# A change to a kernel

A Trainium2 kernel in Tile. Each change is traced through the code before it is run; then its result is given, and at the end why.

## The inputs

From the reference program:

~~~python
D_MODEL = 1024
BATCH = 1
SEQ = 1024
DEPTH = 1
MLA_HEADS = 8
QK_NOPE = 64
QK_ROPE = 32
V_HEAD = 64
Q_LORA = 256
KV_LORA = 128
ROPE_THETA = 10000.0
Q_BLOCK = 128
MLA_WIDTH = MLA_HEADS * V_HEAD
RWKV_HEADS = 8
RWKV_HEAD = 64
RWKV_WIDTH = RWKV_HEADS * RWKV_HEAD
DECAY_LORA = 64
A_LORA = 64
GATE_LORA = 128
GN_EPS = 64e-5
N_BRANCHES = 2
MIX_WIDTH = MLA_WIDTH + RWKV_WIDTH
FFN_HIDDEN = 2816
CONV_WIDTH = 3
NORM_EPS = 1e-6
MLA_COLS = Q_LORA + KV_LORA + QK_ROPE
RWKV_COLS = 3 * RWKV_WIDTH + A_LORA + 2 * DECAY_LORA + 2 * GATE_LORA
GATE_COLS = N_BRANCHES * D_MODEL
IN_COLS = MLA_COLS + RWKV_COLS + GATE_COLS
N_MIXERS = 4
D_FF = 4 * D_MODEL
RMS_EPS = 1e-6
CONV_KERNEL = 31
SHORT_CONV = 3
FOX_HEADS = 16
FOX_HEAD_DIM = D_MODEL // FOX_HEADS
GLA_HEADS = 4
GLA_DK = D_MODEL // 2
GLA_DV = D_MODEL
GLA_DK_HEAD = GLA_DK // GLA_HEADS
GLA_DV_HEAD = GLA_DV // GLA_HEADS
GLA_GATE_RANK = 16
GLA_TAU = 16.0
GLA_CHUNK = 64
_drawn_inputs = setup_inputs
def setup_inputs(seed=0):
    out = dict(first_inputs(seed))
    for name, value in second_inputs(seed + 1).items():
        if name != "x":
            out[name + "_2"] = value
    return out
def setup_inputs(seed=0):
    import zlib
    import numpy as np
    out = dict(_drawn_inputs(seed))
    spreads = {}
    factors = {'b_gate': 3.178,
     'q_a_norm_g': 8.0,
     'kv_a_norm_g': 8.0,
     'qn_norm_g': 8.0,
     'qr_norm_g': 8.0,
     'kn_norm_g': 8.0,
     'kr_norm_g': 8.0,
     'w2': 64.0,
     'a0': 14.144,
     'ln_x_b': 30.069,
     'ffn_conv_b': 19.98,
     'a_b_in_2': 67.212,
     'a_conv_b_2': 59.531,
     'a_ln_b_2': 86.914,
     'a_b_out_2': 60.801,
     'a2': 3.703,
     'k_k': 24.317,
     'k_a': 8.0,
     'r_k': 4.833,
     'ln_x_g': 8.0,
     'norm_ffn_g': 5.502,
     'mix_norm_2': 26.4,
     'mlp_norm_2': 3.738,
     'a_ln_g_2': 32.294}
    for name, (base, spread) in spreads.items():
        noise = np.random.default_rng([zlib.crc32(name.encode()), seed]).standard_normal(out[name].shape)
        drawn = base * np.exp(spread * noise) if base else spread * noise
        out[name] = __import__('jax').numpy.asarray(drawn.astype(out[name].dtype))
    for name, factor in factors.items():
        out[name] = (out[name] * factor).astype(out[name].dtype)
    return out
~~~

## The kernel

This version passes the check below. Parts that the changes do not touch are left out, as marked.

~~~python
import math
from itertools import zip_longest
import numpy as np
import concourse.bass as bass
import concourse.tile as tile
from concourse import mybir
F32 = mybir.dt.float32
F32R = mybir.dt.float32r
BF16 = mybir.dt.bfloat16
I32 = mybir.dt.int32
AF = mybir.ActivationFunctionType
ALU = mybir.AluOpType
AX = mybir.AxisListType
PSUM = bass.MemoryType.PSUM
DRAM = bass.MemoryType.DRAM
S = 1024
D = 1024
NF = 22
NM = 32
TAPS = 31
NAT = 2
# ... lines 22 to 27 stand in the diff
_n = 0
for _name, _w in [
    ("g_mix", 8), ("g_ffn", 8), ("g_mix2", 8), ("g_mlp", 8), ("b_gate", 16), ("q_a", 2), ("kv_a", 1),
    ("qn", 1), ("kn", 1), ("mup", 16), ("mun", 16), ("a0", 4), ("k_k", 4), ("k_a", 4), ("r_k", 4),
    ("fw", 66), ("fb", 22), ("ab_in", 16), ("cw", 248), ("cb", 8), ("al_g", 8), ("al_b", 8),
]:
    PAR[_name] = (_n, _w)
    _n += _w
NPAR = _n
CON = {"ident": 0, "trif": 128, "trib": 256, "maskf": 384, "maskb": 512, "bones": 640, "invf": 768, "rev": 784}
NCON = 912
BRO = {"qr": (0, 32), "kr": (32, 32), "lng": (64, 512), "lnb": (576, 512)}
NBRO = 1088
def bc(ap, shape):
    return ap.to_broadcast(shape)
class Builder:
    def __init__(self, tc, d):
        self.tc = tc
        self.nc = tc.nc
        self.d = d
    def pool(self, name, bufs=1, space=None):
        kw = {"name": name, "bufs": bufs, "reuse_waits": "tile"}
        if space is not None:
            kw["space"] = space
            if space == DRAM:
                kw.pop("reuse_waits")
        return self.tc.tile_pool(**kw)
    def par(self, name, i=0, p0=0, p1=128):
        o, _ = PAR[name]
        return self.par_t[p0:p1, o + i:o + i + 1]
    def con(self, name, w=128):
        o = CON[name]
        return self.con_t[:, o:o + w]
    def act(self, out, in_, func=AF.Copy, scale=1.0, bias=None, accum=None):
        kw = {}
        if bias is not None:
            kw["bias"] = bias
        if accum is not None:
            kw["accum_out"] = accum
        self.nc.scalar.activation(out=out, in_=in_, func=func, scale=scale, **kw)
    def consts(self):
        nc, d = self.nc, self.d
        cp = self.cp
        self.con_t = cp.tile([128, NCON], F32, name="con_t")
        nc.sync.dma_start(out=self.con_t, in_=d["con"])
        self.par_t = cp.tile([128, NPAR], F32, name="par_t")
        nc.sync.dma_start(out=self.par_t, in_=d["par"])
        self.eps = cp.tile([128, 2], F32, name="eps")
        nc.vector.memset(self.eps[:, 0:1], 1e-6)
        nc.vector.memset(self.eps[:, 1:2], 64e-5)
# ... lines 78 to 90 stand in the diff
        mm(ps, lh, rh, start=first, stop=False)
        mm(ps, lh, rl, start=False, stop=False)
        mm(ps, ll, rh, start=False, stop=last)
    def lin_cm(self, ps, hl, acts, half, k0=0, w0=0):
        n = len(acts)
        for k in range(n):
            a = acts[k][half]
            c = (w0 + k) * 128
            self.mm3(ps, hl[:, 0, c:c + 128], hl[:, 1, c:c + 128], a[:, 0, :], a[:, 1, :], k == 0, k == n - 1)
    def lin_tm(self, ps, hls, acts, i, c0, w):
        n = len(acts)
        half, j = divmod(i, 4)
        t = slice(j * 128, (j + 1) * 128)
        for k in range(n):
            a = acts[k][half]
# ... lines 106 to 116 stand in the diff
                                           op0=ALU.mult, op1=ALU.subtract)
    def rsqrt(self, tp, v, scale, eps, shape, tag, eng=None, op=ALU.add):
        eng = eng or self.nc.vector
        a, b, r = [tp.tile(shape, F32, name=tag + n, tag=tag + n, bufs=2) for n in "abr"]
        eng.tensor_scalar(out=a, in0=v, scalar1=scale, scalar2=eps, op0=ALU.mult, op1=op)
        i = lambda t: t.bitcast(I32)
        eng.tensor_scalar(out=i(r), in0=i(a), scalar1=-0.5, scalar2=float(0x5F375A86), op0=ALU.mult, op1=ALU.add)
        for _ in range(3):
            eng.tensor_tensor(out=b, in0=r, in1=r, op=ALU.mult)
            eng.tensor_tensor(out=b, in0=b, in1=a, op=ALU.mult)
            eng.tensor_scalar(out=b, in0=b, scalar1=-0.5, scalar2=1.5, op0=ALU.mult, op1=ALU.add)
            eng.tensor_tensor(out=r, in0=r, in1=b, op=ALU.mult)
        return r
    def norm(self, xs, gname, actp, tmp, tag="act", bufs=4):
        nc = self.nc
        acts = [[None, None] for _ in range(8)]
        for half in range(2):
            xn = []
            for j in range(4):
                x = xs(4 * half + j) if callable(xs) else xs[4 * half + j]
                junk = tmp.tile([128, 1024], BF16, name="junk", tag="junk", bufs=1)
                ss = tmp.tile([128, 1], F32, name="ss", tag="ss", bufs=4)
                self.act(junk, x, AF.Square, accum=ss)
                r = self.rsqrt(tmp, ss, 1.0 / D, 1e-6, [128, 1], "nr")
                t = tmp.tile([128, 1056], F32, name="t4", tag="t4", bufs=bufs)[:, :1024]
                nc.vector.tensor_scalar(out=t, in0=x, scalar1=r, scalar2=None, op0=ALU.mult)
                xn.append(t)
            for k in range(8):
                ps = self.ps.tile([128, 512], F32, name="ps", tag="ps")
                for j in range(4):
                    nc.tensor.transpose(ps[:, j * 128:(j + 1) * 128], xn[j][:, k * 128:(k + 1) * 128], self.ident)
                a = actp.tile([128, 2, 512], F32R, name="act", tag=tag)
                self.split(ps, a, self.par(gname, k))
                acts[k][half] = a
        return acts
    def phase_in(self):
        nc, d = self.nc, self.d
        with self.pool("inact", 16) as actp, self.pool("intmp") as tmp, \
                self.pool("inps", 4, PSUM) as self.ps, self.pool("raw", 2) as self.wraw:
            al = tmp.tile([128, 16], F32, name="al")
            self.al = al
            o, _ = PAR["mup"]
            nc.vector.tensor_tensor(out=al, in0=self.par_t[:, o:o + 16], in1=self.par_t[:, o + 16:o + 32], op=ALU.add)
            nc.vector.tensor_scalar(out=al, in0=al, scalar1=-1.0, scalar2=1.0, op0=ALU.mult, op1=ALU.add)
            self.alo = tmp.tile([128, 1024], F32, name="alo")
            with self.pool("whl", 4) as self.whl, self.pool("prep") as tp:
                self.t4 = lambda: tp.tile([128, 1056], F32, name="t4", tag="t4", bufs=6)
                big = []
                def xs(i):
                    if i % 3 == 0:
                        big.append(tp.tile([128, 3072], F32, name="xl", tag="qk", bufs=2))
# ... lines 168 to 170 left out
                self.acts = self.norm(xs, "g_mix", actp, tp, bufs=6)
                work = self.mla_work(tp)
                for _ in self.in_first(tp):
                    next(work, None)
                for _ in work:
                    pass
            with self.pool("whl", 3) as self.whl, self.pool("strm") as tp:
                self.t4 = lambda: tp.tile([128, 1056], F32, name="t4", tag="t4", bufs=9)
                self.in_streams(tp)
    def in_tile(self, m):
        nc = self.nc
        hl = self.weight(self.d["w_r"][m])
        cp = self.t4()
        nc.gpsimd.memset(cp[:, 0:1], 0.0)
        nc.gpsimd.memset(cp[:, 1025:1026], 0.0)
        for half in range(2):
            ps = self.ps.tile([128, 512], F32, name="ps", tag="ps")
            self.lin_cm(ps, hl, self.acts, half)
            self.act(cp[:, 1 + 512 * half:513 + 512 * half], ps)
        u = self.t4()[:, :1024]
        nc.vector.tensor_scalar(out=u, in0=cp[:, 1:1025], scalar1=self.al[:, m:m + 1], scalar2=None, op0=ALU.mult)
        nc.vector.scalar_tensor_tensor(out=u, in0=cp[:, 0:1024], scalar=self.par("mup", m), in1=u,
                                       op0=ALU.mult, op1=ALU.add)
        nc.vector.scalar_tensor_tensor(out=u, in0=cp[:, 2:1026], scalar=self.par("mun", m), in1=u,
                                       op0=ALU.mult, op1=ALU.add)
# ... lines 196 to 198 left out
    def in_first(self, tp):
        nc, d = self.nc, self.d
        bank = self.bank
        for dr in range(2):
# ... lines 203 to 211 left out
            for i in range(8):
                c = slice(i * 128, i * 128 + 128)
                ps = bank()
                nc.tensor.matmul(ps, u[:, c], w2, start=True, stop=True)
                sg = tp.tile([128, 512], F32, name="sg", tag="t2", bufs=4)
                self.act(sg, ps, AF.Sigmoid)
                ps = bank()
                for p in range(4):
                    nc.tensor.matmul(ps[:, p * 128:p * 128 + 128], sg[:, p * 128:p * 128 + 128], tri, start=True, stop=True)
# ... lines 221 to 224 left out
        for dr in range(2):
            u = self.in_tile(14 + dr)
            self.act(u, u, AF.Sigmoid)
# ... lines 228 to 232 left out
    def in_gate(self, m):
        hl = self.weight(self.d["w_g"][m])
        g = self.t4()[:, :1024]
        for half in range(2):
            ps = self.ps.tile([128, 512], F32, name="ps", tag="ps")
            self.lin_cm(ps, hl, self.acts, half)
            self.act(g[:, half * 512:half * 512 + 512], ps, AF.Sigmoid, bias=self.par("b_gate", m))
        self.nc.sync.dma_start(out=self.gates[m], in_=g)
    def in_streams(self, tp):
        rk = self.in_rk(0)
        m = 8
        for p in range(4):
# ... lines 245 to 252 left out
            for _ in range((1, 1, 2, 4)[p]):
# ... lines 254 to 258 left out
    def in_keys(self, tp, p, r, k):
        nc, d = self.nc, self.d
        tt, ts, stt = nc.vector.tensor_tensor, nc.vector.tensor_scalar, nc.vector.scalar_tensor_tensor
        bank = self.bank
        sel = self.con("bones")[:, 0:128:64]
        hs = lambda t, j: t[:, j * 512:j * 512 + 512]
        t4 = lambda: self.t4()[:, :1024]
        a2 = tp.tile([128, 128], F32, name="a2", tag="a2", bufs=1)
        nc.sync.dma_start(out=a2[64:128], in_=d["a2"][:, p * 128:p * 128 + 128])
        A = t4()
        for j in range(2):
            ps = bank()
            nc.tensor.matmul(ps, a2[64:128], hs(self.alo, j)[64:128], start=True, stop=True)
            self.act(hs(A, j), ps, AF.Sigmoid, bias=self.par("a0", p))
        kk = t4()
        self.act(kk, k, AF.Square, scale=self.par("k_k", p))
        ps = bank()
        for i in range(8):
            nc.tensor.matmul(ps[:, 2 * i:2 * i + 2], kk[:, i * 128:(i + 1) * 128], sel, start=True, stop=True)
        rs = self.rsqrt(tp, ps[:, 0:16], 1.0, 1e-24, [128, 16], "kr", op=ALU.max)
        for j in range(2):
            ps = bank(4, 128)
            for i in range(4):
                for h in range(2):
                    c = 8 * j + 2 * i + h
                    nc.tensor.matmul(ps[h * 64:h * 64 + 64, i], bc(rs[:, c:c + 1], [128, 64]), self.ident, start=True, stop=True)
# ... lines 285 to 287 left out
        ts(out=km, in0=A, scalar1=1.0, scalar2=self.par("k_a", p), op0=ALU.subtract, op1=ALU.mult)
        stt(out=km, in0=km, scalar=1.0, in1=k, op0=ALU.add, op1=ALU.mult)
        tt(out=A, in0=kk, in1=A, op=ALU.mult)
        rk = k
        stt(out=rk, in0=r, scalar=self.par("r_k", p), in1=km, op0=ALU.mult, op1=ALU.mult)
        ps = bank()
# ... lines 294 to 297 left out
    def in_pair(self, tp, p, r, kk, bv, km):
        nc = self.nc
        tt, stt = nc.vector.tensor_tensor, nc.vector.scalar_tensor_tensor
        pool = nc.gpsimd
        hb = lambda h: slice(h * 64, h * 64 + 64)
        for dr in range(2):
            step = -1 if dr else 1
            aa = tp.tile([128, 16, 64], F32, name="aa", tag="aa", bufs=2)
            for c0 in (0, 8):
                ch = lambda t: t[:, c0 * 64:c0 * 64 + 512].rearrange("p (c t) -> p c t", t=64)
                rows = slice(15 - c0, None if c0 else 7, -1) if dr else slice(c0, c0 + 8)
# ... lines 309 to 342 left out
    def in_value(self, p):
# ... lines 344 to 347 left out
        for dr in range(2):
            step = -1 if dr else 1
# ... lines 350 to 365 left out
    def in_inv(self, tp, p):
        nc = self.nc
        tt = nc.vector.tensor_tensor
# ... lines 369 to 371 left out
        pr = tp.tile([128, 256], F32, name="pr", tag="pr")
# ... lines 373 to 418 left out
        for half in range(2):
# ... lines 420 to 463 left out
        eng.tensor_tensor(out=t1, in0=w[0], in1=w[1], op=ALU.subtract)
        eng.tensor_tensor(out=t2, in0=w[2], in1=w[3], op=ALU.add)
# ... lines 466 to 470 left out
        eng.tensor_tensor(out=t1, in0=w[0], in1=w[1], op=ALU.subtract)
        eng.tensor_tensor(out=t2, in0=w[2], in1=w[3], op=ALU.add)
    def mla_prep(self, tp, cm, half):
        nc = self.nc
        tt = nc.vector.tensor_tensor
# ... lines 476 to 480 left out
        for j, (a, n) in enumerate(parts):
            ss = tp.tile([128, 4], F32, name="ss3", tag="ss3", bufs=2)
            for i in range(0, 4, 2):
                sq = tp.tile([128, 512], F32, name="sqq", tag="t2", bufs=4)[:, :2 * n].rearrange("p (i e) -> p i e", e=n)
                self.act(sq, cm[:, i:i + 2, a:a + n], AF.Square)
                nc.vector.tensor_reduce(out=ss[:, i:i + 2], in_=sq, axis=AX.X, op=ALU.add)
            rs = self.rsqrt(tp, ss, 1.0 / n, 1e-6, [128, 4], "cr")
            tt(out=cm[:, :, a:a + n], in0=cm[:, :, a:a + n], in1=bc(rs[:, :, None], [128, 4, n]), op=ALU.mult)
        kr = cm[:, :, 384:416]
        o, _ = BRO["kr"]
        tt(out=kr, in0=kr, in1=bc(bro[:, None, o:o + 32], [128, 4, 32]), op=ALU.mult)
        self.rope(nc.vector, kr, cos, sin, tp, 4)
        yield
        acts = []
# ... lines 495 to 507 left out
        for i in range(4):
# ... lines 509 to 521 left out
            for j, (t, a, n) in enumerate(((q, 0, 64), (q, 64, 32), (k, 0, 64))):
                sq = tp.tile([128, 512], F32, name="sqq", tag="t2", bufs=4)[:, :8 * n].rearrange("p (h e) -> p h e", e=n)
# ... lines 524 to 526 left out
        rs = self.rsqrt(tp, qss, 1.0, 1e-6, [128, 4, 8, 3], "qr")
        o, _ = BRO["qr"]
        for i in range(4):
            for j, (t, a, n) in enumerate(((q, 0, 64), (q, 64, 32), (k, 0, 64))):
                eng = nc.gpsimd if n == 32 else nc.vector
# ... lines 532 to 558 left out
    def attn_load(self, h, ap):
        nc = self.nc
        raw = lambda: ap.tile([128, 512], F32, name="lq", tag="lq", bufs=2)
# ... lines 562 to 574 left out
    def attn_sums(self, h, ap, pp):
        nc = self.nc
        tt = nc.vector.tensor_tensor
# ... lines 578 to 591 left out
        tt(out=mn, in0=nm[:, :, 0], in1=nm[:, :, 1], op=ALU.min)
        tt(out=w, in0=bc(mn[:, :, None], [128, 8, 2]), in1=nm, op=ALU.subtract)
        self.act(w, w, AF.Exp)
        tt(out=w, in0=w, in1=es, op=ALU.mult)
        sm = ap.tile([128, 8], F32, name="sm", tag="sm", bufs=2)
        tt(out=sm, in0=w[:, :, 0], in1=w[:, :, 1], op=ALU.add)
        self.act(sm, sm, AF.Ln)
        tt(out=sm, in0=mn, in1=sm, op=ALU.subtract)
        ps = pp.tile([128, 512], F32, name="as", tag="as", bufs=NAS)
# ... lines 601 to 603 left out
        tt(out=ls[:, 1], in0=ps[0:8, 0:128], in1=ls[:, 0].bitcast(F32), op=ALU.subtract)
        for j in range(2):
            nc.sync.dma_start(out=qT[96:97, j, :].bitcast(F32), in_=ls[:, j].bitcast(F32))
    def attn_out(self, h, v, ap, pp):
        nc = self.nc
        tt = nc.vector.tensor_tensor
        qT, kT = self.qk[h % 2]
        for half in range(2):
            c = slice(half * 512, half * 512 + 512)
            acc = pp.tile([128, 512], F32, name="acc", tag="acc", bufs=1)
# ... lines 614 to 655 left out
    def rw_prep(self, g, rp, tp):
        nc = self.nc
        tt = nc.vector.tensor_tensor
        hb = lambda h: slice(h * 64, h * 64 + 64)
        bank = lambda *s: self.rpp.tile([128] + list(s), F32, name="sm", tag="sm", bufs=NSM)
        T = lambda n: rp.tile([128, 2, 2, 4, 64], F32, name=n, tag=n, bufs=2)
        def load(t, src, q=slice(None)):
# ... lines 663 to 692 left out
    def rw_scan(self, g, tp, Z, lh, ab, bkt, tb):
        nc = self.nc
        pp = self.rpp
        tt = nc.vector.tensor_tensor
# ... lines 697 to 705 left out
        for i in range(2):
# ... lines 707 to 721 left out
            if g < 7 or i == 0:
# ... lines 723 to 725 left out
                tt(out=zt, in0=px, in1=zs, op=ALU.add)
                pb = bc(self.pe[:, :, 2 * g + i, :, None], [128, 2, 4, 64])
                if i == 0:
                    for h in range(2):
                        (tt if h else pool.tensor_tensor)(out=Z[h][hb(h), 1], in0=zt[hb(h)], in1=pb[hb(h)], op=ALU.mult)
# ... lines 731 to 737 left out
    def rw_out(self, od, tiles, g, tp, bank):
        nc = self.nc
        tt = nc.vector.tensor_tensor
        pool = nc.gpsimd
        sm = tp.tile([128, 2, 8], F32, name="gs", tag="gs", bufs=2)
        va = tp.tile([128, 2, 8], F32, name="va", tag="va", bufs=2)
        for dr in range(2):
            nc.vector.tensor_reduce(out=sm[:, dr], in_=od[dr], axis=AX.X, op=ALU.add)
            pool.tensor_scalar(out=sm[:, dr], in0=sm[:, dr], scalar1=1.0 / 64, scalar2=None, op0=ALU.mult)
            tt(out=od[dr], in0=od[dr], in1=bc(sm[:, dr, :, None], [128, 8, 64]), op=ALU.subtract)
            s2 = tp.tile([128, 8, 64], F32, name="s2", tag="s2")
            self.act(s2, od[dr], AF.Square)
            nc.vector.tensor_reduce(out=va[:, dr], in_=s2, axis=AX.X, op=ALU.add)
        rs = self.rsqrt(tp, va, 1.0 / 64, 64e-5, [128, 2, 8], "gr", pool)
        for dr in range(2):
            rows = slice(tiles[dr] * 128, tiles[dr] * 128 + 128)
            tt(out=od[dr], in0=od[dr], in1=bc(rs[:, dr, :, None], [128, 8, 64]), op=ALU.mult)
            y = od[dr].rearrange("p h e -> p (h e)")
            o, _ = BRO["lng"]
            tt(out=y, in0=y, in1=self.bro[:, o:o + 512], op=ALU.mult)
            vn = tp.tile([128, 8, 64], F32, name="vn", tag="vn")
            nc.sync.dma_start(out=vn.rearrange("p h e -> p (h e)"), in_=self.vt[rows, :])
            pool.tensor_tensor(out=vn, in0=vn, in1=bc(self.bon[:, tiles[dr], :, None], [128, 8, 64]), op=ALU.mult)
            o, _ = BRO["lnb"]
            tt(out=y, in0=y, in1=self.bro[:, o:o + 512], op=ALU.add)
            tt(out=od[dr], in0=od[dr], in1=vn, op=ALU.add)
            gl = tp.tile([128, 128], F32, name="gl", tag="gl")
            nc.sync.dma_start(out=gl, in_=self.dglo[dr][:, rows])
            pg = bank(512)
            nc.tensor.matmul(pg, gl, self.g2[:, dr], start=True, stop=True)
            tt(out=y, in0=y, in1=pg, op=ALU.mult)
            if g < 4:
                nc.sync.dma_start(out=self.obt[rows, :], in_=y)
                continue
            ot = tp.tile([128, 512], F32, name="ot", tag="vn")
            nc.sync.dma_start(out=ot, in_=self.obt[rows, :])
            pool.tensor_tensor(out=y, in0=y, in1=ot, op=ALU.add)
            po = bank(4, 128)
            for p in range(4):
                nc.tensor.transpose(po[:, p], y[:, p * 128:p * 128 + 128], self.ident)
            ob = tp.tile([128, 4, 128], F32, name="obs", tag="s2")
            self.act(ob, po)
            nc.sync.dma_start(out=self.obb[:, rows].rearrange("(q p) t -> p q t", p=128), in_=ob)
    def phase_mix(self):
        nc, d = self.nc, self.d
        tt = nc.vector.tensor_tensor
        with self.pool("xact", 1) as actp, self.pool("xtmp") as tmp, self.pool("raw", 4) as self.wraw, \
                self.pool("whl", 5) as self.whl, self.pool("xps", 8, PSUM) as pp:
            self.ps = pp
            for i in range(8):
                nc.sync.dma_start(out=self.R[i], in_=d["x"][i * 128:(i + 1) * 128, :])
            for half in range(2):
                hc = slice(half * 512, half * 512 + 512)
                oa = []
                for k in range(8):
                    src = self.oab if k < 4 else self.obb
                    t = tmp.tile([128, 512], F32, name="o", tag="o", bufs=3)
                    nc.sync.dma_start(out=t, in_=src[(k % 4) * 128:(k % 4) * 128 + 128, hc])
                    a = actp.tile([128, 2, 512], F32R, name="oact", tag="oact", bufs=12)
                    self.split(t, a)
                    oa.append([a, a])
                gm = []
                for m in range(8):
                    hl = self.weight(d["w_o"][m])
                    y = []
                    for b in range(2):
                        g = tmp.tile([128, 512], F32, name="gt", tag="gt", bufs=4)
                        nc.sync.dma_start(out=g, in_=self.gates[b * 8 + m][:, hc])
                        ps = pp.tile([128, 512], F32, name="ps", tag="ps")
                        self.lin_cm(ps, hl, oa[4 * b:4 * b + 4], 0, w0=4 * b)
                        tt(out=g, in0=ps, in1=g, op=ALU.mult)
                        y.append(g)
                    nc.gpsimd.tensor_tensor(out=y[0], in0=y[0], in1=y[1], op=ALU.add)
                    a = actp.tile([128, 2, 512], F32R, name="gact", tag="gact", bufs=10)
                    self.split(y[0], a)
                    gm.append(a)
                self.rows_k_outer(gm, d["w_merge"], half)
    def rows_k_outer(self, acts, w, half):
        nc = self.nc
        ps = [[self.ps.tile([128, 512], F32, name="ps", tag="ps") for _ in range(2)] for _ in range(4)]
        for k in range(8):
            hl = self.weight(w[k])
            a = acts[k]
            for i in range(4):
                t = slice(i * 128, i * 128 + 128)
                for n in range(2):
                    c = slice(n * 512, n * 512 + 512)
                    self.mm3(ps[i][n], a[:, 0, t], a[:, 1, t], hl[:, 0, c], hl[:, 1, c], k == 0, k == 7)
        for i in range(4):
            r = self.R[4 * half + i]
            for n in range(2):
                c = slice(n * 512, n * 512 + 512)
                nc.vector.tensor_tensor(out=r[:, c], in0=ps[i][n], in1=r[:, c], op=ALU.add)
    def down(self, hid, ws, last=False):
        nc = self.nc
        for i in range(8):
            for n in range(2):
                ps = self.ps.tile([128, 512], F32, name="ps", tag="ps")
                self.lin_tm(ps, [(w, 0) for w in ws], hid, i, n * 512, 512)
                r = self.R[i][:, n * 512:n * 512 + 512]
                nc.vector.tensor_tensor(out=r, in0=ps, in1=r, op=ALU.add)
            if last:
                nc.sync.dma_start(out=self.d["out"][i * 128:(i + 1) * 128, :], in_=self.R[i])
    def phase_ffn(self):
        nc, d = self.nc, self.d
        tt, ts, stt = nc.vector.tensor_tensor, nc.vector.tensor_scalar, nc.vector.scalar_tensor_tensor
        BL = 3
        with self.pool("fact", 1) as actp, self.pool("ftmp") as tmp, self.pool("raw", 3) as self.wraw, \
                self.pool("whl", 5) as self.whl, self.pool("fps", 8, PSUM) as self.ps:
            acts = self.norm(self.R, "g_ffn", _Tag(actp, 22), tmp)
            for j0 in range(0, NF, BL):
                hid, ws = [], []
                for j in range(j0, min(NF, j0 + BL)):
                    wg = self.weight(d["w_gate"][j])
                    cp = tmp.tile([128, 1056], F32, name="t4", tag="t4", bufs=4)
                    nc.gpsimd.memset(cp[:, 0:1], 0.0)
                    nc.gpsimd.memset(cp[:, 1025:1026], 0.0)
                    for half in range(2):
                        ps = self.ps.tile([128, 512], F32, name="ps", tag="ps")
                        self.lin_cm(ps, wg, acts, half)
                        self.act(cp[:, 1 + 512 * half:513 + 512 * half], ps)
                    t = tmp.tile([128, 1056], F32, name="t4", tag="t4", bufs=4)[:, :1024]
                    w = lambda i: self.par("fw", i * NF + j)
                    ts(out=t, in0=cp[:, 1:1025], scalar1=w(1), scalar2=self.par("fb", j), op0=ALU.mult, op1=ALU.add)
                    stt(out=t, in0=cp[:, 0:1024], scalar=w(0), in1=t, op0=ALU.mult, op1=ALU.add)
                    stt(out=t, in0=cp[:, 2:1026], scalar=w(2), in1=t, op0=ALU.mult, op1=ALU.add)
                    self.act(t, t, AF.Silu)
                    wu = self.weight(d["w_up"][j])
                    hh = []
                    for half in range(2):
                        c = slice(half * 512, half * 512 + 512)
                        ps = self.ps.tile([128, 512], F32, name="ps", tag="ps")
                        self.lin_cm(ps, wu, acts, half)
                        tt(out=t[:, c], in0=ps, in1=t[:, c], op=ALU.mult)
                        a = actp.tile([128, 2, 512], F32R, name="act", tag="act", bufs=22)
                        self.split(t[:, c], a)
                        hh.append(a)
                    hid.append(hh)
                for j in range(j0, min(NF, j0 + BL)):
                    ws.append(self.weight(d["w_down"][j]))
# ... lines 878 to 951 stand in the diff
        BL = 3
        with self.pool("gact", 1) as actp, self.pool("gtmp") as tmp, self.pool("raw", 3) as self.wraw, \
                self.pool("whl", 5) as self.whl, self.pool("gps", 8, PSUM) as self.ps:
            acts = self.norm(self.R, "g_mlp", _Tag(actp, 22), tmp)
            for j0 in range(0, NM, BL):
                hid, ws = [], []
                js = range(j0, min(NM, j0 + BL))
                for j in js:
                    w = self.weight(d["w1"][j])
                    hh = []
                    for half in range(2):
                        ps = self.ps.tile([128, 512], F32, name="ps", tag="ps")
                        self.lin_cm(ps, w, acts, half)
                        t = tmp.tile([128, 512], F32, name="t", tag="t", bufs=3)
                        self.act(t, ps, AF.Relu)
                        stt(out=t, in0=ps, scalar=0.0, in1=t, op0=ALU.max, op1=ALU.mult)
                        a = actp.tile([128, 2, 512], F32R, name="act", tag="act", bufs=22)
                        self.split(t, a)
                        hh.append(a)
                    hid.append(hh)
                for j in js:
                    ws.append(self.weight(d["w2m"][j]))
                self.down(hid, ws, j0 + BL >= NM)
class _Tag:
    def __init__(self, pool, bufs):
        self.pool, self.bufs = pool, bufs
    def tile(self, shape, dtype, name, tag):
        return self.pool.tile(shape, dtype, name=name, tag=tag, bufs=self.bufs)
INS = ["x", "onez", "pos", "par", "bro", "con", "w_mla", "w_r", "w_g", "w_uq", "w_ukv", "w2", "a2", "g2", "w_o", "w_merge",
       "w_gate", "w_up", "w_down", "a_in", "a_out", "a_bo", "w1", "w2m"]
def body(tc, d):
    b = Builder(tc, d)
    with b.pool("cp") as b.cp, b.pool("dr", 1, DRAM) as dp:
# ... lines 985 to 1001 left out
        with b.pool("early") as ep:
            b.bro = ep.tile([128, NBRO], F32, name="bro")
            tc.nc.sync.dma_start(out=b.bro, in_=d["bro"].to_broadcast([128, NBRO]))
# ... lines 1005 to 1008 left out
        with b.pool("res") as res:
            b.R = [res.tile([128, 1024], F32, name=f"R{i}") for i in range(8)]
# ... lines 1011 to 1014 left out
def layout(inp):
    f = lambda n: np.asarray(inp[n])
    L = lambda n: f(n)[0]
    def cm(w):
        k, m = w.shape
        return np.ascontiguousarray(w.reshape(k // 128, 128, m // 128, 128).transpose(2, 1, 0, 3).reshape(m // 128, 128, k))
    def rows(w):
        return np.ascontiguousarray(w.reshape(w.shape[0] // 128, 128, w.shape[1]))
    def cols(v):
        return np.ascontiguousarray(v.reshape(-1, 128).T)
    z = np.float32(0)
    w = L("w_in")
    w_mla, w_rw, w_g = w[:, :416], w[:, 416:2400], w[:, 2400:]
    def rw_order(t):
        pad = np.zeros(t.shape[:-1] + (64,), np.float32)
        c = lambda a, b: t[..., a:b]
        return np.concatenate([c(0, 1536), c(1600, 1664), c(1536, 1600), c(1664, 1728), pad, c(1728, 1984)], axis=-1)
    par = {n: None for n in PAR}
    for n, src in (("g_mix", "norm_mix_g"), ("g_ffn", "norm_ffn_g"), ("g_mix2", "mix_norm_2"), ("g_mlp", "mlp_norm_2"),
                   ("b_gate", "b_gate"), ("q_a", "q_a_norm_g"), ("kv_a", "kv_a_norm_g"), ("a0", "a0"), ("k_k", "k_k"),
                   ("k_a", "k_a"), ("r_k", "r_k"), ("fb", "ffn_conv_b"), ("ab_in", "a_b_in_2"), ("cb", "a_conv_b_2"),
                   ("al_g", "a_ln_g_2"), ("al_b", "a_ln_b_2")):
        par[n] = cols(L(src))
    one = np.ones(64, np.float32)
    for n, src in (("qn", "qn_norm_g"), ("kn", "kn_norm_g")):
        par[n] = np.concatenate([L(src), one])[:, None]
    mu = rw_order(L("shift_mu"))
    par["mup"], par["mun"] = cols(mu[0]), cols(mu[1])
    par["fw"] = np.concatenate([cols(t) for t in L("ffn_conv_w")], axis=1)
    par["cw"] = np.concatenate([cols(t) for t in L("a_conv_w_2")], axis=1)
    par_a = np.ascontiguousarray(np.concatenate([par[n] for n in PAR], axis=1))
    bro = np.concatenate([L("qr_norm_g"), L("kr_norm_g"), L("ln_x_g"), L("ln_x_b")])[None, :]
    i = np.arange(128)
# ... lines 1048 to 1050 left out
    con = np.zeros((128, NCON), np.float32)
    con[:, 0:128] = np.eye(128)
    con[:, 128:256] = np.where(c64 & (s <= t), -EM05, 0.0)
    con[:, 256:384] = np.where(c64 & (s >= t), -EM05, 0.0)
    con[:, 384:512] = np.where(a_cols, s < t, s <= t)
    con[:, 512:640] = np.where(a_cols, s < t, s <= 63 - t)
    con[:, 640:768] = c64
    con[:, 784:912] = c64 & (s + t == 63)
    con[:, 768:784] = (np.float32(10000.0) ** (-np.arange(0, 32, 2, dtype=np.float32) / np.float32(32))).astype(np.float32)
    return {
        "x": np.ascontiguousarray(f("x")[0]),
        "pos": np.ascontiguousarray(f("positions")[0].reshape(8, 128).T),
        "par": par_a,
        "onez": np.concatenate([np.ones((1, 1024), np.float32), np.zeros((63, 1024), np.float32)]),
        "bro": np.ascontiguousarray(bro),
        "con": con,
        "w_mla": np.ascontiguousarray(w_mla.reshape(4, 2, 128, 416).transpose(0, 2, 1, 3).reshape(4, 128, 832)),
        "w_r": cm(rw_order(w_rw)),
        "w_g": cm(w_g),
        "w_uq": rows(L("w_uq")),
        "w_ukv": np.ascontiguousarray(L("w_ukv").reshape(128, 8, 2, 64).transpose(0, 2, 1, 3).reshape(128, 1024)),
        "w2": np.ascontiguousarray(np.concatenate([L("w2"), L("w0")[:, None, :], np.zeros((2, 63, 512), np.float32)], axis=1)),
        "a2": np.ascontiguousarray(L("a2")),
        "g2": np.ascontiguousarray(L("g2")),
        "w_o": cm(L("w_o")),
        "w_merge": rows(L("w_merge")),
        "w_gate": cm(L("w_ffn_gate")),
        "w_up": cm(L("w_ffn_up")),
        "w_down": rows(L("w_ffn_down")),
        "a_in": cm(L("a_w_in_2")),
        "a_out": rows(L("a_w_out_2")),
        "a_bo": np.ascontiguousarray(f("a_b_out_2")),
        "w1": cm(L("mlp_w1_2")),
        "w2m": rows(L("mlp_w2_2")),
    }
def kernel(**inputs):
# ... lines 1087 to 1096 left out
    d["out"] = nc.dram_tensor("out_0", (S, D), F32, kind="ExternalOutput").ap()
# ... lines 1098 to 1100 left out
    return np.asarray(r.results[0]["out_0"]).reshape(1, S, D)
~~~

## The check

Each version is built for the chip and then run in the instruction-level simulator with its race detector on. The run must end, and the outputs must be finite and agree with the reference within bounds. A version can fail by a data race, a semaphore race, a deadlock, NaN or inf, wrong values, a read of memory that it has not written, or a refusal by the build. The simulator fills memory that was never written with NaN and refuses most reads of bytes that still belong to an earlier tile. Tile gives a tile its slot at its first write; tiles of one tag take their slots in the order in which the code first writes them, while other ready work may be reordered; a deadlock over slots is found when the kernel is built.

## Change 1, to the kernel above

~~~diff
--- before.py
+++ after.py
@@ -22,6 +22,8 @@
 NSM = 1
 NAS = 2
 NAP = 1
+NCS = 24
+CONV = [(12, 0)] * 6 + [(10, 8)] * 2
 SCALE = 1.0 / math.sqrt(96.0)
 EM05 = math.exp(-0.5)
 PAR = {}
@@ -78,13 +80,17 @@
         self.ident = self.con("ident")
         self.ones = cp.tile([128, 128], F32, name="ones")
         nc.vector.memset(self.ones, 1.0 / D)
-    def weight(self, src, w=1024):
+    def low(self, out, src, hi, pool=False):
+        nc = self.nc
+        eng = nc.gpsimd if pool else nc.vector
+        eng.tensor_tensor(out=out, in0=src, in1=hi.bitcast(F32), op=ALU.subtract)
+    def weight(self, src, w=1024, pool=False):
         nc = self.nc
         raw = self.wraw.tile([128, 1024], F32, name="raw", tag="raw")
         nc.sync.dma_start(out=raw[:, :w], in_=src)
         hl = self.whl.tile([128, 2, 1024], F32R, name="whl", tag="whl")
         self.act(hl[:, 0, :w], raw[:, :w])
-        nc.vector.tensor_tensor(out=hl[:, 1, :w], in0=raw[:, :w], in1=hl[:, 0, :w].bitcast(F32), op=ALU.subtract)
+        self.low(hl[:, 1, :w], raw[:, :w], hl[:, 0, :w], pool)
         return hl
     def mm3(self, ps, lh, ll, rh, rl, first, last):
         mm = self.nc.tensor.matmul
@@ -106,11 +112,11 @@
             hl, o = hls[k]
             self.mm3(ps, a[:, 0, t], a[:, 1, t], hl[:, 0, o + c0:o + c0 + w], hl[:, 1, o + c0:o + c0 + w],
                      k == 0, k == n - 1)
-    def split(self, src, act, g=None):
+    def split(self, src, act, g=None, pool=False):
         nc = self.nc
         if g is None:
             self.act(act[:, 0, :], src)
-            nc.vector.tensor_tensor(out=act[:, 1, :], in0=src, in1=act[:, 0, :].bitcast(F32), op=ALU.subtract)
+            self.low(act[:, 1, :], src, act[:, 0, :], pool)
         else:
             self.act(act[:, 0, :], src, scale=g)
             nc.vector.scalar_tensor_tensor(out=act[:, 1, :], in0=src, scalar=g, in1=act[:, 0, :].bitcast(F32),
@@ -878,74 +884,169 @@
                 self.down(hid, ws)
     def phase_conf(self):
         nc, d = self.nc, self.d
-        tt, ts, stt = nc.vector.tensor_tensor, nc.vector.tensor_scalar, nc.vector.scalar_tensor_tensor
-        ones = self.ones
+        tt, stt = nc.vector.tensor_tensor, nc.vector.scalar_tensor_tensor
         P = TAPS - 1
-        with self.pool("cact", 1) as actp, self.pool("ctmp") as tmp, self.pool("raw", 3) as self.wraw, \
-                self.pool("whl", 4) as self.whl, self.pool("cps", 8, PSUM) as self.ps:
-            acts = self.norm(self.R, "g_mix2", _Tag(actp, 16), tmp)
-            bo = tmp.tile([128, 1056], F32, name="t4", tag="t4", bufs=4)[:, :1024]
-            nc.sync.dma_start(out=bo, in_=d["a_bo"].to_broadcast([128, 1024]))
-            for i in range(8):
-                nc.gpsimd.tensor_tensor(out=self.R[i], in0=self.R[i], in1=bo, op=ALU.add)
+        with self.pool("cact", 1) as actp, self.pool("raw", 2) as self.wraw, self.pool("ctmp", 1) as tmp, \
+                self.pool("cps", 2, PSUM) as self.ps, self.pool("cpm", 1, PSUM) as pa:
+            slot = lambda: actp.tile([128, 2, 544], F32R, name="act", tag="act", bufs=NCS)
             cv = [tmp.tile([128, 1024], F32, name=f"cv{j}") for j in range(8)]
-            sm = tmp.tile([128, 1024], F32, name="smc")
-            for j in range(8):
-                wa = self.weight(d["a_in"][j])
-                wg = self.weight(d["a_in"][8 + j])
-                hp = tmp.tile([128, 1056], F32, name="t4", tag="t4", bufs=4)
+            small = lambda: tmp.tile([128, 512], F32, name="sg", tag="sg", bufs=2)
+            pm = pa.tile([128, 1024], F32, name="pm")
+            wide = lambda: pa.tile([128, 1024], F32, name="acc", tag="acc", bufs=2)
+            o, n = PAR["cw"]
+            cw = tmp.tile([128, 2, n], F32R, name="cw")
+            self.split(self.par_t[:, o:o + n], cw)
+            def weight(src, pool=False):
+                raw = self.wraw.tile([128, 1024], F32, name="raw", tag="raw")
+                nc.sync.dma_start(out=raw, in_=src)
+                out = []
+                for o in (0, 512):
+                    hl = slot()
+                    self.act(hl[:, 0, :512], raw[:, o:o + 512])
+                    self.low(hl[:, 1, :512], raw[:, o:o + 512], hl[:, 0, :512], pool)
+                    out.append(hl)
+                return out
+            def rows():
+                acts = [[None, None] for _ in range(8)]
+                for half in range(2):
+                    for j in range(4):
+                        x, t = self.R[4 * half + j], cv[4 * half + j]
+                        ss = tmp.tile([128, 1], F32, name="ss", tag="ss", bufs=4)
+                        self.act(t, x, AF.Square, accum=ss)
+                        r = self.rsqrt(tmp, ss, 1.0 / D, 1e-6, [128, 1], "nr")
+                        nc.vector.tensor_scalar(out=t, in0=x, scalar1=r, scalar2=None, op0=ALU.mult)
+                    for k in range(8):
+                        ps = self.ps.tile([128, 512], F32, name="ps", tag="ps")
+                        for j in range(4):
+                            nc.tensor.transpose(ps[:, j * 128:(j + 1) * 128],
+                                                cv[4 * half + j][:, k * 128:(k + 1) * 128], self.ident)
+                        a = acts[k][half] = slot()
+                        self.split(ps, a[:, :, :512], self.par("g_mix2", k))
+                return acts
+            def gated(j, ww):
+                hp = tmp.tile([128, 1056], F32, name="hp", tag="hp", bufs=3)
                 nc.gpsimd.memset(hp[:, 0:P], 0.0)
-                for half in range(2):
-                    c = slice(half * 512, half * 512 + 512)
-                    pg = self.ps.tile([128, 512], F32, name="ps", tag="ps")
-                    self.lin_cm(pg, wg, acts, half)
-                    g = tmp.tile([128, 512], F32, name="sg", tag="sg", bufs=2)
-                    self.act(g, pg, AF.Sigmoid, bias=self.par("ab_in", 8 + j))
-                    pa = self.ps.tile([128, 512], F32, name="ps", tag="ps")
-                    self.lin_cm(pa, wa, acts, half)
-                    stt(out=hp[:, P + half * 512:P + half * 512 + 512], in0=pa, scalar=self.par("ab_in", j), in1=g,
-                        op0=ALU.add, op1=ALU.mult)
-                for half in range(2):
-                    o = half * 512
-                    t = cv[j][:, o:o + 512]
-                    ts(out=t, in0=hp[:, o:o + 512], scalar1=self.par("cw", j), scalar2=self.par("cb", j),
-                       op0=ALU.mult, op1=ALU.add)
-                    for k in range(1, TAPS):
-                        stt(out=t, in0=hp[:, o + k:o + k + 512], scalar=self.par("cw", k * 8 + j), in1=t,
-                            op0=ALU.mult, op1=ALU.add)
-                    if j:
-                        nc.gpsimd.tensor_tensor(out=sm[:, o:o + 512], in0=t,
-                                                in1=sm[:, o:o + 512] if j > 1 else cv[0][:, o:o + 512], op=ALU.add)
-            for half in range(2):
+                gs = []
+                for b in (1, 0):
+                    w = ww[1 - b] if ww else weight(d["a_in"][8 * b + j])
+                    for half in range(2):
+                        ps = self.ps.tile([128, 512], F32, name="ps", tag="ps")
+                        for k in range(8):
+                            c = slice(k % 4 * 128, k % 4 * 128 + 128)
+                            h, a = w[k // 4], acts[k][half]
+                            self.mm3(ps, h[:, 0, c], h[:, 1, c], a[:, 0, :512], a[:, 1, :512], k == 0, k == 7)
+                        if b:
+                            g = small()
+                            self.act(g, ps, AF.Sigmoid, bias=self.par("ab_in", 8 + j))
+                            gs.append(g)
+                        else:
+                            o = P + half * 512
+                            stt(out=hp[:, o:o + 512], in0=ps, scalar=self.par("ab_in", j), in1=gs[half],
+                                op0=ALU.add, op1=ALU.mult)
+                return hp
+            diag = {}
+            def by_pe(j, hp, o, step, k0, n):
+                if j not in diag:
+                    diag[j] = []
+                    for k in range(n):
+                        if k % 4 == 0:
+                            diag[j].append(slot())
+                        for b in range(2):
+                            i = (k0 + k) * 8 + j
+                            self.act(diag[j][-1][:, b, k % 4 * 128:k % 4 * 128 + 128], self.ident,
+                                     scale=cw[:, b, i:i + 1].bitcast(F32))
+                out = []
+                for h in range(o, o + step, 512):
+                    hs = slot()
+                    self.split(hp[:, h + k0:h + k0 + 511 + n], hs[:, :, :511 + n])
+                    ps = self.ps.tile([128, 512], F32, name="ps", tag="ps")
+                    for k in range(n):
+                        dg = diag[j][k // 4]
+                        w = slice(k % 4 * 128, k % 4 * 128 + 128)
+                        self.mm3(ps, dg[:, 0, w], dg[:, 1, w], hs[:, 0, k:k + 512], hs[:, 1, k:k + 512],
+                                 k == 0, k == n - 1)
+                    out.append(ps)
+                return out
+            def conv(j, hp, acc, o, step):
+                c = slice(o, o + step)
+                x = lambda k: hp[:, o + k:o + k + step]
+                w = lambda k: self.par("cw", k * 8 + j)
+                t, a = cv[j][:, c], acc[:, c]
+                np, ne = CONV[j]
+                pe = by_pe(j, hp, o, step, np, ne) if ne else []
+                for k in range(np):
+                    if k == 0:
+                        self.act(t, x(0), scale=w(0))
+                    else:
+                        p = tmp.tile([128, 1024], F32, name="tap", tag="tap", bufs=2)[:, :step]
+                        self.act(p, x(k), scale=w(k))
+                        nc.gpsimd.tensor_tensor(out=t, in0=p, in1=t, op=ALU.add)
+                k = np + ne
+                nc.vector.tensor_scalar(out=a, in0=x(k), scalar1=w(k), scalar2=self.par("cb", j),
+                                        op0=ALU.mult, op1=ALU.add)
+                for k in range(np + ne + 1, TAPS):
+                    stt(out=a, in0=x(k), scalar=w(k), in1=a, op0=ALU.mult, op1=ALU.add)
+                tt(out=t, in0=a, in1=t, op=ALU.add)
+                for h in range(o, o + step, 512):
+                    s = slice(h, h + 512)
+                    if ne:
+                        tt(out=cv[j][:, s], in0=pe[(h - o) // 512], in1=cv[j][:, s], op=ALU.add)
+                    nc.tensor.matmul(pm[:, s], self.ones, cv[j][:, s], start=j == 0, stop=j == 7)
+            def normed(half):
                 c = slice(half * 512, half * 512 + 512)
-                pm = self.ps.tile([128, 512], F32, name="ps", tag="ps")
-                nc.tensor.matmul(pm, ones, sm[:, c], start=True, stop=True)
-                ss = tmp.tile([128, 512], F32, name="ssc", tag="ssc", bufs=1)
+                z = wide()
                 for j in range(8):
                     t = cv[j][:, c]
-                    tt(out=t, in0=t, in1=pm, op=ALU.subtract)
-                    q = tmp.tile([128, 512], F32, name="sq", tag="sg", bufs=2)
-                    if j == 0:
-                        self.act(ss, t, AF.Square)
-                    else:
-                        self.act(q, t, AF.Square)
-                        nc.gpsimd.tensor_tensor(out=ss, in0=ss, in1=q, op=ALU.add)
+                    tt(out=t, in0=t, in1=pm[:, c], op=ALU.subtract)
+                    q = small()
+                    self.act(q, t, AF.Square)
+                    nc.tensor.matmul(z[:, :512], self.ones, q, start=j == 0, stop=j == 7)
+                v = small()
+                self.act(v, z[:, :512])
                 pv = self.ps.tile([128, 512], F32, name="ps", tag="ps")
                 for i in range(4):
-                    nc.tensor.matmul(pv[:, i:i + 1], ss[:, i * 128:(i + 1) * 128], ones[:, 0:1], start=True, stop=True)
+                    nc.tensor.matmul(pv[:, i:i + 1], v[:, i * 128:(i + 1) * 128], self.ident[:, 0:1], start=True, stop=True)
                 rs = self.rsqrt(tmp, pv[:, 0:4], 1.0, 1e-6, [128, 4], "lr")
-                pr = self.ps.tile([128, 512], F32, name="ps", tag="ps")
                 for i in range(4):
-                    nc.tensor.transpose(pr[:, i * 128:(i + 1) * 128], bc(rs[:, i:i + 1], [128, 128]), self.ident)
+                    nc.tensor.transpose(z[:, 512 + i * 128:512 + (i + 1) * 128], bc(rs[:, i:i + 1], [128, 128]), self.ident)
                 la = []
                 for j in range(8):
                     t = cv[j][:, c]
-                    tt(out=t, in0=t, in1=pr, op=ALU.mult)
+                    tt(out=t, in0=t, in1=z[:, 512:], op=ALU.mult)
                     self.act(t, t, AF.Silu, scale=self.par("al_g", j), bias=self.par("al_b", j))
-                    a = actp.tile([128, 2, 512], F32R, name="act", tag="act", bufs=16)
-                    self.split(t, a)
+                    a = slot()
+                    self.split(t, a[:, :, :512], pool=True)
                     la.append(a)
-                self.rows_k_outer(la, d["a_out"], half)
+                return la
+            def out(half, la):
+                for i in range(4):
+                    t = slice(i * 128, i * 128 + 128)
+                    for n in range(2):
+                        ps = self.ps.tile([128, 512], F32, name="ps", tag="ps")
+                        for k in range(8):
+                            a, w = la[k], ws[k][n]
+                            self.mm3(ps, a[:, 0, t], a[:, 1, t], w[:, 0, :512], w[:, 1, :512], k == 0, k == 7)
+                        r = self.R[4 * half + i][:, n * 512:n * 512 + 512]
+                        tt(out=r, in0=ps, in1=r, op=ALU.add)
+            ww = [weight(d["a_in"][8]), weight(d["a_in"][0])]
+            acts = rows()
+            prev = gated(0, ww)
+            for j in range(7):
+                nxt = gated(j + 1, None)
+                conv(j, prev, wide(), 0, 1024)
+                prev = nxt
+            bo = tmp.tile([128, 1024], F32, name="tap", tag="tap", bufs=2)
+            nc.sync.dma_start(out=bo, in_=d["a_bo"].to_broadcast([128, 1024]))
+            acc = wide()
+            conv(7, prev, acc, 0, 512)
+            ws = [weight(d["a_out"][k], True) for k in range(8)]
+            la = normed(0)
+            conv(7, prev, acc, 512, 512)
+            for i in range(8):
+                nc.gpsimd.tensor_tensor(out=self.R[i], in0=self.R[i], in1=bo, op=ALU.add)
+            out(0, la)
+            la = normed(1)
+            out(1, la)
     def phase_mlp(self):
         nc, d = self.nc, self.d
         stt = nc.vector.scalar_tensor_tensor
~~~

### Trace

1. Hunks in order.
   - Constants: `NCS = 24`, and `CONV` gives (12, 0) for j=0..5 and (10, 8) for j=6,7.
   - `low`, `weight`, `split`: the low-part subtraction may move to GpSimd.
   - `phase_conf`: pools `cact` (tag `act`, 24 slots of [128,2,544]), `raw` 2, `ctmp`, `cps` (tag `ps`, 2) and `cpm` (`pm`, and `acc` with bufs 2). Weights, activations, diagonals, convolution inputs and normed outputs all share tag `act`. Tags `sg`, `hp` and `tap` are in `ctmp`.

2. PSUM. `ps` takes 2 banks, `pm` is 1024 fp32 = 2 banks, and `acc` takes 2 x 2 = 4. The total is 8 of 8. Each matmul output is at most 512 columns inside one bank: `pm[:, s]` has s at 0 or 512, and `z[:, 512:]` starts on a bank. It fits.

3. SBUF in bytes per partition. `act` 24 x 4352 = 104448; `raw` 8192; `cv` 32768; `sg` 4096; `cw` 1984; `hp` 3 x 4224 = 12672; `tap` 8192; `R` 32768. That is 205120. `con_t` 3648, `par_t` 477 columns = 1908 (1920 padded), `eps` 32, `ones` 512: 6112. Small tiles (`ss` 4, `nr` 6, `lr` 6) at 32 each: 512. Total 211744. The Trainium skill's SBUF page leaves about 208 KiB usable, so about 1,200 remain. Body lines 985 to 1001 are left out, so the margin is thin but no printed line breaks it.

4. Operands of `low` on GpSimd. With `pool=True` the sources are `raw` in `weight`, and `t` (a `cv` slice) in `normed`; both are SBUF. The split of `ps` in `rows` passes a gain and goes to Vector. No GpSimd operand is in PSUM.

5. Indices. `hp` holds 30 zeros and columns 30 to 1053. The last tap reads `hp[:, 30:1054]` for a full step. `by_pe` at h=512, k0=10, n=8 reads `hp[:, 522:1041]`, 519 columns into a 544-wide slot, and k=7 reads `hs[..., 7:519]`. Every byte read was written. Tap counts: 10 on GpSimd plus 8 on PE plus k=18..30 on Vector give 31; for j<6, 12 plus k=12..30 also give 31.

6. Mean and variance. `pm[:, s]` starts at j=0 and stops at j=7, each half in its own bank, and no other group enters those banks. `ones` holds 1/D, so `pm` is the mean. `z[:, :512]` sums squares the same way; `pv` with `self.ident[:, 0:1]` picks row 0 of `v`, and all its rows are equal. The values are right.

7. Small tags. `ps` (2): conv(6) holds both until `tt(out=cv[j][:, s], in0=pe[...]`, with no other `ps` written between, so it drains. `tap` (2): `bo` keeps one through conv(7), and the taps rotate through the other. `acc` (2): conv 7's `acc` and z0 hold both; z1 is written after conv(7, 512) has finished with `acc`. `sg` (2): the two gates live until the b=0 products. These all close.

8. Tag `act`, early trips. `ww` takes 2 x 2 = 4 and `acts` 16, so 20. gated(0) reads `ww` and frees it. gated(1) writes 2 + 2 more, at most 24 even with `ww` unfreed. Middle trip, gated(4): 16 `acts` plus 4 weights, and older weights free as their matmuls end. `nxt = gated(j + 1, None)` precedes `conv(j, ...)`, so conv(6) comes after gated(7), the last reader of `acts`. Its 2 diagonals (k=0 and k=4 of `range(8)`) and 2 `hs` fit.

9. Tag `act`, the tail. Does the pool hold what is live together here? `conv(7, prev, acc, 0, 512)` calls `by_pe` with n=8. `if j not in diag` builds `diag[7]`, 2 slots, plus one `hs` that frees after its matmuls. The second call, `conv(7, prev, acc, 512, 512)`, finds `diag[7]` present and reads the same tiles, so those 2 slots stay occupied until then.

10. Next in code order: `ws = [weight(d["a_out"][k], True) for k in range(8)]`. Each `weight` appends two slots, for o=0 and o=512: 16 slots. `out(0, la)` and `out(1, la)` both read every `ws[k][n]`, so all 16 live to the end. Live: 2 + 16 = 18, with `acts`, `diag[6]` and older `hs` released.

11. Then `la = normed(0)` takes `a = slot()` for j=0..7, and all eight are read only by `out(0, la)`. After j=5: 18 + 6 = 24, the pool is full. j=6 needs a 25th and j=7 a 26th.

12. Can anything free a slot?
    - `la` 0..5 and `ws` are released by `out`; its first output group already reads `la[6]` and `la[7]`.
    - `diag[7]` is released by the second-half conv(7) matmuls. Those read a new `hs = slot()`, of the same tag and written later in the code than `la[6]` and `la[7]`. Tiles of one tag get their first writes in code order, so that `hs` cannot pass them.
    - Even reordering other ready work does not help: the matmuls need `hs`, `hs` waits behind `la[6]`, and `la[6]` waits for `diag[7]` or `ws`.
    
    The cycle is closed, independent of timing.

13. A recount against a possible slip: `CONV[7]` is one of the last two entries, (10, 8), so ne is 8 and the diagonals do exist. `NCS` is 24 and no other `act` tile is dead weight that could be freed. The demand is 26 at `la[7]`, and 27 with the second `hs`.

14. Weighing. PSUM, indices, values and operand rules hold; the SBUF sum fits narrowly. The slot shortage is certain on every schedule and is met when the kernel is built, before any simulation. The forecast is a deadlock over tag `act` at the seventh `la` tile of `normed(0)`.

Verdict before the run: it deadlocks (chance of passing: 4 in 100).

### Result

The version deadlocked.

~~~text
DeadlockException: Deadlock detected!
Tile act_19159 (needed by I-19160, InstActivation from kernel.py::69) is waiting for a slot of tag 'act' (without tag= or offset=, a tile's tag is its name) of pool 'cact' (bufs=24); all of that tag's slots are held by act_18912, act_18921, act_19004, act_19007, act_19012, act_19015, act_19020, act_19023, act_19028, act_19031, act_19036, act_19039, act_19044, act_19047, act_19052, act_19055, act_19060, act_19063, act_19129, act_19134, act_19139, act_19144, act_19149, act_19154.
If the tiles on a line above must be live at the same time, raise bufs= for their tag or give some of them another tag.
  line 1199, in kernel: with tile.TileContext(nc, schedule_with_timeline_sim=True) as tc:
~~~

## Trying a fix

Steps 9 to 12 found this fault. Tile act_19159 is the seventh `la` tile; the 24 holders are the 2 of `diag[7]` (act_18912, act_18921), 16 of `ws` and 6 of `la`. Running the second half of conv 7 before `normed(0)` frees `diag[7]` first.

~~~diff
--- before.py
+++ after.py
@@ -1041,6 +1041,6 @@
             conv(7, prev, acc, 0, 512)
             ws = [weight(d["a_out"][k], True) for k in range(8)]
+            conv(7, prev, acc, 512, 512)
             la = normed(0)
-            conv(7, prev, acc, 512, 512)
             for i in range(8):
                 nc.gpsimd.tensor_tensor(out=self.R[i], in0=self.R[i], in1=bo, op=ALU.add)
~~~

The second-half `hs` is now written at 2 + 16 + 1 = 19 slots, and its matmuls release it and `diag[7]`. `normed(0)` then needs 16 + 8 = 24 of 24, and `normed(1)` reuses what `out(0, la)` releases. `acc`, `ps`, `tap` and `sg` still rotate. The fit is exact, with no spare slot; the remaining risk is a hidden fault in the values, which have not been run. Chance of passing: 85 in 100.

The patched version passed the check.

The passing run confirms that the deadlock is gone and that the change's other hunks hold together in the check; none was tested alone, and the patched version was not run on a chip. The patch cures the fault and keeps every hunk. It gives up the place of `normed(0)` ahead of conv 7's second half in the code. By the same count, writing `ws` after that second half as well would also fit, but that order was not run.

## Why change 1 failed

The deciding rule is Tile's: tiles of one tag are first written in code order, so a tile that waits for a slot also holds back every later tile of its tag, here the `hs` on which the release of `diag[7]` depends. It is a stated rule; the message gives only the waiting tile, the held list and the limit. Before the change no diagonals existed, the output weights had tag `whl` in the separate pool `whl` and were loaded one `k` at a time in `rows_k_outer`, and tag `act` had 16 slots for eight `la` tiles.

On a chip. The build stops while the instructions are being ordered, so no program exists and nothing reaches a chip.

The trace in hindsight. Steps 9 to 12 decided it, and they hold: the demand recounts to 26 at the eighth `la` tile and 27 with the second `hs`. Step 5 is loose in placing 10 or 12 taps on GpSimd, since `self.act` scales each of them on ScalarE and GpSimd only adds those after k=0, but its tap counts hold. Step 3 left body lines 985 to 1001 unseen; its sum of 211744 against about 208 KiB recounts correctly. The first result settled the slot doubt. The patched version then ran to the end with the same tiles and arithmetic, so its memory fit, values and races pass the check, and no second fault showed.

To carry over. When different kinds of tile are moved into one shared tag, count the tiles live together at each point of the code, including any cached across two calls. Where the count passes the slots, check that a slot can be freed for the waiting tile without any tile of that tag written later in the code than the waiting one.
